# A change to a kernel

A Trainium2 kernel in raw Bass. Each change is traced through the code before it is run; then its result is given, and at the end why.

## The inputs

From the reference program:

~~~python
D_MODEL = 1024
BATCH = 1
SEQ = 512
DEPTH = 1
GRID_W = 64
CTX_LEN = 256
HEAD_DIM = 64
A_Q_HEADS = D_MODEL // (2 * HEAD_DIM)
A_KV_HEADS = A_Q_HEADS // 4
B_Q_HEADS = D_MODEL // (2 * HEAD_DIM)
B_KV_HEADS = B_Q_HEADS // 4
A_Q_DIM = A_Q_HEADS * HEAD_DIM
A_KV_DIM = A_KV_HEADS * HEAD_DIM
B_Q_DIM = B_Q_HEADS * HEAD_DIM
B_KV_DIM = B_KV_HEADS * HEAD_DIM
PROJ_SIZES = (A_Q_DIM, A_KV_DIM, A_KV_DIM, B_Q_DIM, B_KV_DIM, B_KV_DIM)
IN_DIM = A_Q_DIM + 2 * A_KV_DIM + B_Q_DIM + 2 * B_KV_DIM
MIX_DIM = A_Q_DIM + B_Q_DIM
WINDOW = 128
BLOCK = 128
ROPE_THETA = 10000.0
N_GROUPS = 4
EXPERTS_PER_GROUP = 8
N_EXPERTS = N_GROUPS * EXPERTS_PER_GROUP
TOP_K_IN_GROUP = 2
EXPERT_FF = D_MODEL // 2
EPS = 1e-6
NEG_INF = -1e30
kernel_name = 'hymba_style_dual_attention_hier_moe_dit'
_drawn_inputs = setup_inputs
def setup_inputs(seed: int = 0) -> dict:
    key = jax.random.key(seed)
    ks = jax.random.split(key, 24)
    L, D = DEPTH, D_MODEL
    def normal(k, shape, scale):
        return jax.random.normal(k, shape, dtype=jnp.float32) * scale
    def gain(k, shape):
        return 1.0 + normal(k, shape, 0.02)
    return {
        'x': normal(ks[0], (BATCH, SEQ, D), 1.0),
        'c': normal(ks[1], (BATCH, D), 1.0),
        'ctx': normal(ks[2], (BATCH, CTX_LEN, D), 1.0),
        'c_ctx': normal(ks[3], (D,), 1.0),
        'w_mod': normal(ks[4], (L, D, 6 * D), 0.5 * D ** -0.5),
        'b_mod': normal(ks[5], (L, 6 * D), 0.02),
        'attn_pre_norm': gain(ks[6], (L, D)),
        'attn_post_norm': gain(ks[7], (L, D)),
        'w_in': normal(ks[8], (L, D, IN_DIM), D ** -0.5),
        'a_sink': normal(ks[9], (L, A_Q_HEADS), 0.5),
        'b_q_norm': gain(ks[10], (L, HEAD_DIM)),
        'b_k_norm': gain(ks[11], (L, HEAD_DIM)),
        'a_out_norm': gain(ks[12], (L, A_Q_DIM)),
        'b_out_norm': gain(ks[13], (L, B_Q_DIM)),
        'w_out': normal(ks[14], (L, MIX_DIM, D), MIX_DIM ** -0.5),
        'ffn_pre_norm': gain(ks[15], (L, D)),
        'ffn_post_norm': gain(ks[16], (L, D)),
        'w_group': normal(ks[17], (L, D, N_GROUPS), D ** -0.5),
        'b_group': normal(ks[18], (L, N_GROUPS), 0.01),
        'w_router': normal(ks[19], (L, D, N_EXPERTS), D ** -0.5),
        'b_router': normal(ks[20], (L, N_EXPERTS), 0.01),
        'w_gate': normal(ks[21], (L, N_EXPERTS, D, EXPERT_FF), D ** -0.5),
        'w_up': normal(ks[22], (L, N_EXPERTS, D, EXPERT_FF), D ** -0.5),
        'w_down': normal(ks[23], (L, N_EXPERTS, EXPERT_FF, D), EXPERT_FF ** -0.5),
    }
def setup_inputs(seed=0):
    import zlib
    import numpy as np
    out = dict(_drawn_inputs(seed))
    spreads = {}
    factors = {'attn_pre_norm': 3.969,
     'attn_post_norm': 3.997,
     'a_sink': 8.0,
     'b_q_norm': 8.0,
     'b_k_norm': 8.0,
     'a_out_norm': 3.803,
     'b_out_norm': 4.438,
     'ffn_post_norm': 8.0,
     'b_router': 4.312}
    for name, (base, spread) in spreads.items():
        noise = np.random.default_rng([zlib.crc32(name.encode()), seed]).standard_normal(out[name].shape)
        drawn = base * np.exp(spread * noise) if base else spread * noise
        out[name] = jnp.asarray(drawn.astype(out[name].dtype))
    for name, factor in factors.items():
        out[name] = (out[name] * factor).astype(out[name].dtype)
    return out
~~~

## The kernel

This version passes the check below. Parts that the changes do not touch are left out, as marked.

~~~python
import numpy as np
import concourse.bass as bass
from concourse import mybir
from contextlib import ExitStack
F32 = mybir.dt.float32
F32R = mybir.dt.float32r
BF16 = mybir.dt.bfloat16
I32 = mybir.dt.int32
ALU = mybir.AluOpType
ACT = mybir.ActivationFunctionType
AX = mybir.AxisListType
P = 128
D = 1024
SEQ, CTX = 512, 256
NT, NC = SEQ // P, CTX // P
KEYS = SEQ + CTX
NKB = KEYS // P
KD = D // P
IN_DIM = 1536
HD = 64
# ... lines 21 to 28 left out
CHUNK = 512
NMOD = 6 * D // CHUNK
# ... lines 31 to 33 left out
SCALE = HD ** -0.5
# ... lines 35 to 38 left out
for _name, _width in (("ident", P), ("cos", NT * HD), ("sin", NT * HD), ("selb", P), ("sel2", 2),
# ... lines 40 to 44 left out
def shape_constants():
# ... lines 46 to 50 left out
    axis = HD // 2
    inv = (THETA ** (-np.arange(0, axis, 2, dtype=np.float32) / axis)).astype(np.float32)
    tok = np.arange(SEQ)
    ang = np.concatenate([(tok // GRID_W).astype(np.float32)[:, None] * inv,
                          (tok % GRID_W).astype(np.float32)[:, None] * inv], axis=1)
    cos = np.repeat(np.cos(ang), 2, axis=1).reshape(NT, P, HD)
    sin = np.repeat(np.sin(ang), 2, axis=1).reshape(NT, P, HD)
# ... lines 58 to 60 left out
    put("selb", np.repeat((np.arange(P) % 32 == 0)[:, None], P, axis=1))
    put("sel2", np.stack([np.arange(P) % 32 == 0, np.arange(P) % 32 == 1], axis=1))
# ... lines 63 to 69 left out
def backbone_layer(nc, x, c, ctx_tok, c_ctx, w_mod, b_mod, attn_pre, attn_post, w_in, a_sink, bq_norm, bk_norm,
                   a_out, b_out, w_out, ffn_pre, ffn_post, w_group, b_group, w_router, b_router,
                   w_gate, w_up, w_down, cst_dram, out):
    KB = 1024
# ... lines 74 to 76 left out
    def at(name, shape, dt, off):
        return nc.alloc_sbuf_tensor_at(name, shape, dt, offset=BASE + off)
# ... lines 79 to 85 left out
    mslot = [at(f"mslot{j}", [P, KD, CHUNK], F32, 16 * KB * j) for j in range(4)]
    Q = at("Q", [P, HEADS, SEQ], F32R, 32 * KB)
    junk_in = at("junk_in", [P, D], F32, 144 * KB)
    V = at("V", [P, NKB, KVH * HD], F32, 64 * KB)
    pn = at("pn", [P, IN_DIM], F32, 70 * KB)
    QS = at("QS", [P, HEADS, 2 * HD], F32R, 76 * KB)
    rope_tmp = at("rope_tmp", [P, 2, 10, HD], F32, 76 * KB)
    KS = at("KS", [P, KVH, 2, 2 * HD], F32R, 84 * KB)
    gains = at("gains", [P, 10, HD], F32, 88 * KB)
    bmod = at("bmod", [NMOD, CHUNK], F32, 88 * KB + 2560)
    modrow = at("modrow", [P, CHUNK], F32, 88 * KB + 2560 + 2048)
    spad = at("spad", [P, KD, 32], F32, 88 * KB + 2560 + 4096)
    PT = [at(f"PT{j}", [P, 2, NKB, SEQ], F32, o * KB) for j, o in enumerate((70, 0))]
    mix_tmp = at("mix_tmp", [P, D], F32, 64 * KB)
    rest_tmp = at("rest_tmp", [P, D], F32, 68 * KB)
    junk = at("junk", [P, D], F32, 72 * KB)
    grp_junk = at("grp_junk", [P, 512], F32, 166 * KB)
    end_junk = at("end_junk", [P, D], F32, 120 * KB)
    mixg = at("mixg", [P, D], F32, 16 * KB)
    mixA = at("mixA", [P, D], F32, 76 * KB)
    oT = [at(f"oT{g}", [P, KD // 2, SEQ], F32, o * KB) for g, o in enumerate((24, 40))]
    win = at("win", [P, KD, IN_DIM], F32, 96 * KB)
    wout = at("wout", [P, KD, D], F32, 96 * KB)
    onat = at("onat", [P, NT, D], F32, 128 * KB)
    h2T = at("h2T", [P, KD, SEQ], F32, 128 * KB)
    hT = at("hT", [P, KD, KEYS], F32, 144 * KB)
# ... lines 112 to 119 left out
    xT = at("xT", [P, KD, P], F32, 112 * KB)
# ... lines 121 to 170 left out
    wr = keep("wr", [P, KD, NG + NE], F32)
# ... lines 172 to 175 left out
    modcol = keep("modcol", [P, 4, 2, KD], F32)
# ... lines 177 to 180 left out
    bss = keep("bss", [P, 10], F32)
# ... lines 182 to 194 left out
    with ctx:
        PS = ctx.enter_context(nc.psum_tensor("PS", [P, 8, CHUNK], F32))
# ... lines 197 to 201 left out
        w_in_in = [sem(f"w_in_in{n}") for n in range(3)]
        slot_full = [sem(f"slot_full{j}_{h}") for j in range(6) for h in range(2)]
        slot_used = [sem(f"slot_used{j}_{h}") for j in range(6) for h in range(2)]
        (act_own, dve_own, pool_own, bf_ready, spad_zero, cols_done, spad_ready, ncol_ready, in_sq, in_rstd, xn_ready,
         mod_done, modrow_ready, modx_done, modx_taken, xt_done, hTx_ready, hTc_ready, qkv_done,
         pn_ready, bsq_ready, brstd_ready, roped, high_ready, heads_ready, stk_t) = map(sem, (
            "act_own", "dve_own", "pool_own", "bf_ready", "spad_zero", "cols_done", "spad_ready", "ncol_ready",
            "in_sq", "in_rstd", "xn_ready", "mod_done", "modrow_ready", "modx_done", "modx_taken",
            "xt_done", "hTx_ready", "hTc_ready", "qkv_done", "pn_ready", "bsq_ready", "brstd_ready",
            "roped", "high_ready", "heads_ready", "stk_t"))
        stk_evac = [sem("stk_evac_act"), sem("stk_evac_dve")]
# ... lines 213 to 228 left out
        end_ready = [sem("end_first_ready"), sem("end_second_ready")]
        final_added, y_half, bmod_in, sum_ready, ta_ready, ctx_in, xtx_out, xtc_out = map(sem, (
            "final_added", "y_half", "bmod_in", "sum_ready", "ta_ready", "ctx_in", "xtx_out", "xtc_out"))
        last_split, last_scat, row_done, row_taken, mixg_ready, x1_ready = map(sem, (
            "last_split", "last_scat", "row_done", "row_taken", "mixg_ready", "x1_ready"))
        block = ctx.enter_context(nc.Block())
        GROUPS = {ti: (range(6) if ti < NT else range(4, 6)) for ti in range(NT + NC)}
        TURN = [0, 1, NT, 2, 3, NT + 1]
        LAST_TURN = len(TURN) - 1
        MODS = {1: 4, 3: 6, 4: 8}
        BANKS = [3 if ti < NT else 2 for ti in TURN]
        STK = {}
        for ti in TURN:
            for g in GROUPS[ti]:
                STK[ti, g] = len(STK)
        def stk_count(upto, parity):
            return (upto + 1 - parity) // 2
        UNITS = [(pr, qt, hh) for pr in range(8) for qt in range(NT) for hh in range(2)]
        def window(pr, qt):
            return (max(0, qt - 1), min(NT - 1, qt + 1)) if pr < 4 else (0, NT - 1)
        def score_span(pr, qt):
            lo, hi = window(pr, qt)
            n = (hi - lo + 1) * P
# ... lines 252 to 254 left out
        def heads_evac(ti, parity, eng, copy):
            for g in GROUPS[ti]:
                n = STK[ti, g]
                if n % 2 != parity:
                    continue
                eng.wait_ge(stk_t, n + 1)
                src = PS[:, 3 * (TURN.index(ti) % 2) + g % 3, :]
                cols = slice(ti * P, (ti + 1) * P)
                if g < 4:
                    copy(Q[:, 4 * g:4 * g + 4, cols], src.rearrange("p (h t) -> p h t", h=4)).then_inc(stk_evac[parity], 1)
                else:
                    v = 2 * (g - 4)
                    copy(K[:, v:v + 2, :, cols],
                         src.rearrange("p (v o t) -> p v o t", v=2, o=2)).then_inc(stk_evac[parity], 1)
# ... lines 269 to 274 left out
        def _(sp):
# ... lines 276 to 290 left out
            for n in range(3):
                sp.dma_start(win[:, :, n * 512:(n + 1) * 512],
                             w_in[0][:, n * 512:(n + 1) * 512].rearrange("(k p) n -> p k n", p=P)
                             ).then_inc(w_in_in[n], 16)
            for i in range(4, NMOD):
# ... lines 296 to 312 left out
            sp.wait_ge(qkv_done, 3 * NT + 2 * NC)
# ... lines 314 to 344 left out
        def _(pe):
            mm, tr = nc.tensor.matmul, nc.tensor.transpose
# ... lines 347 to 349 left out
            def mod_chunk(i):
                pe.wait_ge(wmod_in[mod_slot(i)], 16 if i < 4 else 16 * ((i - 4) // 2 + 2))
                if i:
                    pe.wait_ge(modrow_ready, i)
                for kk in range(2):
                    for g in range(4):
                        mm(PS[32 * g:32 * g + 32, 6, :], spad[:, 2 * g + kk, :], mslot[mod_slot(i)][:, 2 * g + kk, :],
                           start=(kk == 0), stop=(kk == 1 and g > 0))
                mm(PS[0:32, 6, :], ident[0:NMOD, i:i + 1].to_broadcast([NMOD, 32]), bmod[:, :],
                   start=False, stop=True).then_inc(mod_done, 1)
            def mod_spread(i):
                pe.wait_ge(modrow_ready, i + 1)
                if i:
                    pe.wait_ge(modx_taken, i)
                else:
                    pe.wait_ge(ncol_ready, 1)
                if i // 2 in (2, 5):
                    last = mm(PS[:, 7, :], k_("selb"), modrow[:, :], start=True, stop=True)
                else:
                    for b in range(4):
                        last = mm(PS[:, 7, 2 * b:2 * b + 2], modrow[:, b * P:(b + 1) * P], k_("sel2"),
                                  start=True, stop=True)
                last.then_inc(modx_done, 1)
# ... lines 373 to 384 left out
            for i in (0, 1):
                mod_chunk(i)
                mod_spread(i)
            pe.wait_ge(xn_ready, NT + NC)
            x_transposes(range(0, KD // 2))
            mod_chunk(2)
            x_transposes(range(KD // 2, KD))
            mod_spread(2)
            mod_chunk(3)
# ... lines 394 to 428 stand in the diff
                        pe.wait_ge(stk_evac[(n - 3) % 2], (n - 3) // 2 + 1)
                    for q in range(4):
# ... lines 431 to 436 stand in the diff
                    last = mm(PS[:, 5, 0:NG + NE], modcol[:, 2, 0, k:k + 1].to_broadcast([P, P]), wr[:, k, :],
                              start=(k == 0), stop=(k == KD - 1))
                last.then_inc(row_done, 1)
            for t in range(NT + NC):
                project(t)
                if t == LAST_TURN:
# ... lines 443 to 449 stand in the diff
            mod_spread(NMOD - 1)
            pe.wait_ge(row_taken, 1)
            head_transposes(LAST_TURN)
            pe.wait_ge(stk_evac[0], stk_count(len(STK), 0))
            pe.wait_ge(stk_evac[1], stk_count(len(STK), 1))
            pe.wait_ge(modx_taken, NMOD)
            pe.wait_ge(bf_ready, 1)
            def scores(u):
                pr, qt, hh = UNITS[u]
                if u >= 2:
                    pe.wait_ge(p_ready, u - 1)
                kv, h = kv_head(pr), 2 * pr + hh
                lo, hi = window(pr, qt)
# ... lines 463 to 466 left out
                if end <= CHUNK:
                    o = S[:, 0:end].rearrange("p (a n) -> p a n", a=2)
                    a = lo * P // CTX
                    keys = lambda part: K[:, kv, part, :].rearrange("p (c n) -> p c n", n=CTX)[:, a::2 - a, :]
                else:
                    o = S[:, off:CHUNK]
                    keys = lambda part: K[:, kv, part, lo * P:(hi + 1) * P]
                mm(o, q, keys(0), start=True, stop=False)
                last = mm(o, q, keys(1), start=False, stop=not masks)
                for m, jb in masks:
                    at_ = off + (jb - lo) * P
                    last = mm(S[:, at_:at_ + P], identb[:, :], maskw[:, m, :], start=False, stop=(m, jb) == masks[-1])
                if end > CHUNK:
                    mm(S[:, CHUNK:end], q, K[:, kv, 0, SEQ:], start=True, stop=False)
                    last = mm(S[:, CHUNK:end], q, K[:, kv, 1, SEQ:], start=False, stop=True)
                last.then_inc(sc_done, 1)
            def prob_transposes(u):
                pr, qt, hh = UNITS[u]
                lo, hi = window(pr, qt)
                pe.wait_ge(p_ready, u + 1)
                if u:
                    pe.wait_ge(ptl_ready, u)
                    pe.wait_ge(ptc_ready, u)
                off, end = score_span(pr, qt)
                for n in range(hi - lo + 1):
                    tr(PS[:, 4, n * P:(n + 1) * P], Pb[:, u % 4, off + n * P:off + (n + 1) * P], ident)
                for n in range(2):
                    last = tr(PS[:, 5, n * P:(n + 1) * P], Pb[:, u % 4, end - CTX + n * P:end - CTX + (n + 1) * P], ident)
                last.then_inc(pt_done, 1)
            def values(pr, n):
# ... lines 497 to 504 left out
                for hh in range(2):
                    last = mm(PS[64 * hh:64 * hh + 64, 6, q0:q1], V[:, kb, kv * HD:(kv + 1) * HD],
# ... lines 507 to 518 left out
                for qt in range(NT):
                    last = tr(PS[:, 7, qt * P:(qt + 1) * P], onat[:, qt, pr * P:(pr + 1) * P], ident)
                last.then_inc(ont_done, 1)
            scores(0)
            scores(1)
            for u, (pr, qt, hh) in enumerate(UNITS):
                if pr >= 4:
# ... lines 526 to 535 stand in the diff
                    o_transposes(pr - 1)
            for n in range(NKB):
                values(7, n)
            o_again(6)
            def out_project(ti, g, halves=(0, 1)):
                for n in halves:
                    if ti and n == 0:
# ... lines 543 to 545 left out
                    for k in range(KD // 2):
                        last = mm(PS[:, 4 + 2 * g + n, :], oT[g][:, k, ti * P:(ti + 1) * P],
                                  wout[:, 4 * g + k, n * 512:(n + 1) * 512], start=(k == 0), stop=(k == KD // 2 - 1))
                    if n:
                        last.then_inc(proj_done[g], 1)
            def h2_transposes(ti):
# ... lines 552 to 555 left out
                for k in range(KD):
                    last = tr(PS[:, k // 4, (k % 4) * P:(k % 4 + 1) * P], x1[:, ti, k * P:(k + 1) * P], ident)
                last.then_inc(h2t_done, 1)
            def logits(ti):
# ... lines 560 to 562 left out
                for k in range(KD):
                    last = mm(PS[:, 2, ti * w:(ti + 1) * w], h2T[:, k, ti * P:(ti + 1) * P], wr[:, k, :],
                              start=(k == 0), stop=(k == KD - 1))
# ... lines 566 to 585 left out
            for ti in range(NT):
                for tj in range(ti + 1):
                    mm(PS[:, 3, ti * NE:(ti + 1) * NE], beforeb[:, :] if tj == ti else onesb[:, :],
                       maskb[:, tj, :], start=(tj == 0), stop=(tj == ti))
            for tj in range(NT):
                last = mm(PS[:, 3, NT * NE:(NT + 1) * NE], onesb[:, :], maskb[:, tj, :], start=(tj == 0), stop=(tj == NT - 1))
            last.then_inc(pos_done, 1)
            SCAT_BANKS = (6, 7, 5)
            def gather(n, ks=range(KD)):
                if 0 in ks:
                    pe.wait_ge(M_ready, n + 1)
                for k in ks:
                    for part in range(3):
                        for ti in range(NT):
                            last = mm(PS[:, k // 4, (k % 4) * P:(k % 4 + 1) * P],
# ... lines 601 to 605 left out
            def scatter(s, bank, done):
# ... lines 607 to 609 left out
                mm(o, lhs, yH[:, half], start=True, stop=False)
                mm(o, lhs, yL[:, half], start=False, stop=True).then_inc(done, 1)
            def product(m, it, between=None):
                for k in range(KD):
# ... lines 614 to 618 left out
                    for e in range(2):
                        last = mm(PS[CAP * e:CAP * (e + 1), 3 + m, :], xT[:, k, CAP * e:CAP * (e + 1)],
                                  slot[j][:, e, k % 4, :], start=(k == 0), stop=(k == KD - 1))
# ... lines 622 to 625 left out
            def expert_pair(it, more=True):
# ... lines 627 to 651 left out
                if more:
                    gather(it + 1, range(6, KD))
                pe.wait_ge(hidT_ready, it + 1)
                for f in range(KF):
                    pe.wait_ge(slot_full[8 + f], 16 * it + 16)
                    for n in range(2):
                        for e in range(2):
                            last = mm(PS[CAP * e:CAP * (e + 1), 6 + n, :], hidT[:, f, CAP * e:CAP * (e + 1)],
# ... lines 660 to 680 left out
        def _(act):
# ... lines 682 to 692 left out
            act.dma_start(gains[:, 0, :], spread(bq_norm[0], [P, HD])).then_inc(small_in, 16)
            act.dma_start(gains[:, 8, :], spread(bk_norm[0], [P, HD])).then_inc(small_in, 16)
# ... lines 695 to 700 left out
            def mod_row(i):
                act.wait_ge(mod_done, i + 1)
                if i:
                    act.wait_ge(modx_done, i)
                fn(modrow[:, :], PS[:, 6, :], ACT.Copy).then_inc(modrow_ready, 1)
            mod_row(0)
# ... lines 707 to 716 left out
            def ctx_out(ks):
                for k in ks:
                    act.wait_ge(xt_done, k + 1)
                    fn(hT[:, k, SEQ:], PS[:, 2 * (k % 3) + 1, 0:CTX], ACT.Copy).then_inc(xtc_out, 1)
            mod_row(1)
            ctx_out(range(0, KD // 2))
            mod_row(2)
            ctx_out(range(KD // 2, KD))
            mod_row(3)
            act.wait_ge(modx_taken, 4)
            act.wait_ge(xtc_out, KD)
            for k in range(KD):
                fn(hT[:, k, SEQ:], hT[:, k, SEQ:], ACT.Identity,
                   bias=modcol[:, 0, 1, k:k + 1], scale=modcol[:, 1, 1, k:k + 1]).then_inc(hTc_ready, 1)
            def heads_out(t):
                ti = TURN[t]
                if t:
                    act.wait_ge(heads_ready, 2 * t)
# ... lines 735 to 740 stand in the diff
                    else:
                        fn(pn[:, 512 + 768 * n:768 + 768 * n], PS[:, b + n, 0:256], ACT.Copy).then_inc(pn_ready, 1)
                    if t in MODS and n < 2:
                        mod_row(MODS[t] + n)
# ... lines 745 to 751 stand in the diff
                    mod_row(NMOD - 1)
                act.wait_ge(roped, t + 1)
                if ti < NT:
                    fn(QS[:, :, 0:HD].rearrange("p (g h) d -> p g h d", g=2),
                       pg[:, :, 0:512].rearrange("p g (h d) -> p g h d", d=HD), ACT.Copy)
                for g in range(2):
                    src = pg[:, g, 512:640].rearrange("p (v o d) -> p v o d", v=2, o=1).to_broadcast([P, 2, 2, HD])
                    last = fn(KS[:, 2 * g:2 * g + 2, 0, :].rearrange("p v (o d) -> p v o d", o=2), src, ACT.Copy)
                last.then_inc(high_ready, 1)
            act_copy = lambda o, i: fn(o, i, ACT.Copy)
            for t in range(NT + NC):
                heads_out(t)
            heads_evac(TURN[LAST_TURN], 0, act, act_copy)
            def context_probs(u):
                pr, qt, hh = UNITS[u]
                act.wait_ge(pt_done, u + 1)
                if pr >= 2:
                    act.wait_ge(av_done, pr - 1)
                fn(PT[pr % 2][:, hh, 4:6, qt * P:(qt + 1) * P], PS[:, 5, 0:CTX].rearrange("p (b t) -> p b t", b=2),
                   ACT.Copy).then_inc(ptc_ready, 1)
# ... lines 772 to 789 left out
            for u, (pr, qt, hh) in enumerate(UNITS):
                off, end = score_span(pr, qt)
                if u and pr >= 4:
                    context_probs(u - 1)
                act.wait_ge(nm_ready, u + 1)
                if u >= 4:
                    act.wait_ge(pt_done, u - 3)
# ... lines 797 to 807 stand in the diff
                    oT_out(pr - 2)
                if 44 <= u < 44 + NT:
                    group_squares(0, [u - 44])
            context_probs(len(UNITS) - 1)
            oT_out(6)
            o_copy(7)
            def mix_a(ti):
# ... lines 815 to 854 left out
            def xT_upper(n):
                act.wait_ge(gx_done, n * 2 + 2)
                for k in range(4, KD):
# ... lines 858 to 860 left out
            def expert_pair(it, more=True):
# ... lines 862 to 867 left out
                for n, done in enumerate((y_half, slot_used[11])):
                    act.wait_ge(done, it + 1)
# ... lines 870 to 889 left out
        def _(dve):
            V_ = nc.vector
            tt, ts, cp = V_.tensor_tensor, V_.tensor_scalar, V_.tensor_copy
            own = [0]
            def then(ins):
                own[0] += 1
                ins.then_inc(dve_own, 1)
                dve.wait_ge(dve_own, own[0])
# ... lines 898 to 903 left out
            V_.memset(onesb[:, :], 1.0).then_inc(bf_ready, 1)
            dve.wait_ge(spad_ready, 2)
            cp(ncol[:, :], PS[:, 7, 16:40]).then_inc(ncol_ready, 1)
            def mod_take(i):
                dve.wait_ge(modx_done, i + 1)
                part, half = i // 2, i % 2
                if part in (2, 5):
                    g = (g1p if part == 2 else g2p)[:, half * CHUNK:(half + 1) * CHUNK]
                    dve.wait_ge(rowgain_in, 32)
                    tt(g, PS[:, 7, :], g, ALU.mult).then_inc(modx_taken, 1)
                    return
                which = {0: 0, 1: 1, 3: 2, 4: 3}[part]
                for who in range(2):
                    src = PS[:, 7, 0:8].rearrange("p (b w) -> p b w", w=2)[:, :, who]
                    dst = modcol[:, which, who, 4 * half:4 * half + 4]
                    if which % 2 == 0:
                        last = cp(dst, src)
                    else:
                        base = 8 * (which // 2) + 4 * half
                        last = V_.scalar_tensor_tensor(out=dst, in0=src, scalar=1.0, in1=ncol[:, base:base + 4],
                                                       op0=ALU.add, op1=ALU.mult)
                last.then_inc(modx_taken, 1)
            dve.wait_ge(ncol_ready, 1)
            mod_take(0)
            dve.wait_ge(in_rstd, 1)
            for ti in range(NT):
                ts(xin[:, ti, :], xin[:, ti, :], rstd[:, S_IN + ti:S_IN + ti + 1], None, ALU.mult).then_inc(xn_ready, 1)
            mod_take(1)
            for k in range(KD):
                dve.wait_ge(xt_done, k + 1)
                cp(hT[:, k, 0:SEQ], PS[:, 2 * (k % 3), :]).then_inc(xtx_out, 1)
            dve.wait_ge(xtx_out, KD)
            for i in (2, 3):
                mod_take(i)
                dve.wait_ge(modx_taken, i + 1)
                for k in range(4 * (i - 2), 4 * (i - 1)):
                    ts(hT[:, k, 0:SEQ], hT[:, k, 0:SEQ], modcol[:, 1, 0, k:k + 1], modcol[:, 0, 0, k:k + 1],
                       ALU.mult, ALU.add).then_inc(hTx_ready, 1)
            dve.wait_ge(small_in, SMALL)
            then(ts(neg_sink[:, :], sink[:, :], -1.0, None, ALU.mult))
            cp(gains[:, 1:8, :], gains[:, 0:1, :].to_broadcast([P, 7, HD]))
            then(cp(gains[:, 9, :], gains[:, 8, :]))
            def heads(t):
                ti = TURN[t]
                latent = ti < NT
                dve.wait_ge(pn_ready, sum(BANKS[:t + 1]))
                if t:
                    dve.wait_ge(stk_t, STK[TURN[t - 1], 5] + 1)
                n0 = 0 if latent else 8
                nb = 10 - n0
                bh = pn[:, 768 + 64 * n0:768 + 640].rearrange("p (h d) -> p h d", d=HD)
                tmp = rope_tmp[:, 0, n0:10, :]
                then(tt(tmp, bh, bh, ALU.mult))
                V_.tensor_reduce(out=bss[:, n0:10], in_=tmp, axis=AX.X, op=ALU.add).then_inc(bsq_ready, 1)
                dve.wait_ge(brstd_ready, t + 1)
                then(tt(bh, bh, brs[:, n0:10].rearrange("p (h o) -> p h o", o=1).to_broadcast([P, nb, HD]), ALU.mult))
                last = tt(bh, bh, gains[:, n0:10, :], ALU.mult)
                pg = pn[:, :].rearrange("p (g s) -> p g s", g=2)
                if latent:
                    then(last)
                    qk = pg[:, :, 0:640].rearrange("p g (h d) -> p g h d", d=HD)
                    qk2 = pg[:, :, 0:640].rearrange("p g (h i w) -> p g h i w", i=HD // 2, w=2)
                    tm2 = rope_tmp[:, :, :, :].rearrange("p g h (i w) -> p g h i w", w=2)
                    a = CST["sin"][0] + ti * HD
                    sn = cst[:, a:a + HD].rearrange("p (o q i w) -> p o q i w", o=1, q=1, w=2)
                    a = CST["cos"][0] + ti * HD
                    cs = cst[:, a:a + HD].rearrange("p (o q d) -> p o q d", o=1, q=1).to_broadcast([P, 2, 10, HD])
                    for w in range(2):
                        last = tt(tm2[:, :, :, :, w], qk2[:, :, :, :, 1 - w],
                                  sn[:, :, :, :, w].to_broadcast([P, 2, 10, HD // 2]), ALU.mult)
                    then(last)
                    then(tt(qk, qk, cs, ALU.mult))
                    last = tt(qk, qk, rope_tmp[:, :, :, :], ALU.add)
                last.then_inc(roped, 1)
                dve.wait_ge(high_ready, t + 1)
                if latent:
                    for g in range(2):
                        tt(QS[:, 8 * g:8 * g + 8, HD:], pg[:, g, 0:512].rearrange("p (h d) -> p h d", d=HD),
                           QS[:, 8 * g:8 * g + 8, 0:HD].bitcast(F32), ALU.subtract)
                for g in range(2):
                    src = pg[:, g, 512:640].rearrange("p (v o d) -> p v o d", v=2, o=1).to_broadcast([P, 2, 2, HD])
                    last = tt(KS[:, 2 * g:2 * g + 2, 1, :].rearrange("p v (o d) -> p v o d", o=2), src,
                              KS[:, 2 * g:2 * g + 2, 0, :].rearrange("p v (o d) -> p v o d", o=2).bitcast(F32),
                              ALU.subtract)
                last.then_inc(heads_ready, 1)
            for t in range(NT + NC):
                heads(t)
                if t + 1 in MODS:
                    mod_take(MODS[t + 1])
                    mod_take(MODS[t + 1] + 1)
                if t == LAST_TURN - 1:
                    mod_take(NMOD - 2)
                    dve.wait_ge(row_done, 1)
                    tt(rbias[:, :], PS[:, 5, 0:NG + NE], rbias[:, :], ALU.add).then_inc(row_taken, 1)
                heads_evac(TURN[t], 1, dve, cp)
            mod_take(NMOD - 1)
            def latent_probs(u):
                pr, qt, hh = UNITS[u]
                lo, hi = window(pr, qt)
                nb = hi - lo + 1
                dve.wait_ge(pt_done, u + 1)
                if pr >= 2:
                    dve.wait_ge(av_done, pr - 1)
                cp(PT[pr % 2][:, hh, lo:hi + 1, qt * P:(qt + 1) * P],
                   PS[:, 4, 0:nb * P].rearrange("p (b t) -> p b t", b=nb)).then_inc(ptl_ready, 1)
            def o_natural(pr):
# ... lines 1010 to 1012 left out
                if pr < 4:
                    dve.wait_ge(sink_ready, 8 * (pr + 1))
                    then(tt(den, rsp, esn[:, 8 * pr:8 * pr + 8], ALU.add))
                    rsp = den
                then(V_.reciprocal(den, rsp))
                dve.wait_ge(ot_done, pr + 1)
                r = den.rearrange("p (q h o) -> p q h o", h=2, o=1).to_broadcast([P, NT, 2, HD])
                tt(onat[:, :, pr * P:(pr + 1) * P].rearrange("p q (h d) -> p q h d", h=2),
                   PS[:, 7, :].rearrange("p (q h d) -> p q h d", q=NT, h=2), r, ALU.mult).then_inc(onat_ready, 1)
            dve.wait_ge(qkv_done, 3 * NT + 2 * NC)
            for u, (pr, qt, hh) in enumerate(UNITS):
# ... lines 1024 to 1026 left out
                then(V_.tensor_reduce(out=mx[:, u % 2:u % 2 + 1], in_=S[:, off:end], axis=AX.X, op=ALU.max))
# ... lines 1028 to 1031 left out
                if pr < 4:
                    h = 2 * pr + hh
                    ts(nm[:, u % 8:u % 8 + 1], mx[:, u % 2:u % 2 + 1], -SCALE, neg_sink[:, h:h + 1],
                       ALU.mult, ALU.min).then_inc(nm_ready, 1)
                else:
                    ts(nm[:, u % 8:u % 8 + 1], mx[:, u % 2:u % 2 + 1], -SCALE, None, ALU.mult).then_inc(nm_ready, 1)
                if u:
                    latent_probs(u - 1)
                if u == 6:
                    for k in range(KD):
                        ts(wr[:, k, :], wr[:, k, :], modcol[:, 3, 0, k:k + 1], None, ALU.mult)
# ... lines 1043 to 1050 left out
            def low_part(ti):
                dve.wait_ge(mid_cut, ti + 1)
                tt(xparts[:, 2, ti, :], rest_tmp[:, :], xparts[:, 1, ti, :], ALU.subtract).then_inc(parts_ready, 1)
            dve.wait_ge(grp_rstd, 2)
            dve.wait_ge(x_again, 16)
            for ti in range(NT):
# ... lines 1057 to 1062 left out
                V_.scalar_tensor_tensor(out=mix_tmp[:, :], in0=PS[:, 6:8, :].rearrange("p b n -> p (b n)"),
                                        scalar=rstd[:, n:n + 1], in1=mixA[:, :], op0=ALU.mult, op1=ALU.add
# ... lines 1065 to 1068 left out
                tt(mixg[:, :], mix_tmp[:, :], g1p[:, :], ALU.mult).then_inc(mixg_ready, 1)
# ... lines 1070 to 1073 left out
                V_.scalar_tensor_tensor(out=x1[:, ti, :], in0=mixg[:, :],
                                        scalar=rstd[:, S_MIX + ti:S_MIX + ti + 1], in1=x1[:, ti, :],
                                        op0=ALU.mult, op1=ALU.add).then_inc(x1_ready, 1)
# ... lines 1077 to 1081 left out
                tt(rest_tmp[:, :], xn2[:, ti % 2, :], xparts[:, 0, ti, :], ALU.subtract).then_inc(rest_ready, 1)
# ... lines 1083 to 1087 left out
            for ti in range(NT):
                last = V_.scalar_tensor_tensor(out=lg[:, ti, :], in0=PS[:, 2, ti * w:(ti + 1) * w],
                                               scalar=rstd[:, S_FFN + ti:S_FFN + ti + 1], in1=rbias[:, :],
                                               op0=ALU.mult, op1=ALU.add)
            then(last)
            def col(v, n):
                return v[:, :].rearrange("p (t o) -> p t o", o=1).to_broadcast([P, NT, n])
            def first_max(one_hot, top, values, n):
                tmp = one_hot
                rev = k_("rev")[:, EPG - n:EPG].rearrange("p (o n) -> p o n", o=1).to_broadcast([P, NT, n])
                then(V_.tensor_reduce(out=top[:, :], in_=values, axis=AX.X, op=ALU.max))
                then(tt(tmp[:, :, :], values, col(top, n), ALU.is_equal))
                then(tt(tmp[:, :, :], tmp[:, :, :], rev, ALU.mult))
                then(V_.tensor_reduce(out=mt_[:, :], in_=tmp[:, :, :], axis=AX.X, op=ALU.max))
                then(tt(one_hot[:, :, :], tmp[:, :, :], col(mt_, n), ALU.is_equal))
            gl = lg[:, :, 0:NG]
            first_max(ohg, gmax, gl, NG)
            tt(g1t[:, :, :], gl, col(gmax, NG), ALU.subtract).then_inc(gdiff, 1)
            el = lg[:, :, NG:].rearrange("p t (g e) -> p t g e", g=NG)
            then(tt(picked[:, :, :, :], el,
                    ohg[:, :, :].rearrange("p t (g o) -> p t g o", o=1).to_broadcast([P, NT, NG, EPG]), ALU.mult))
            then(V_.tensor_reduce(out=es[:, :, :], in_=picked[:, :, :, :].rearrange("p t g e -> p t e g"),
                                  axis=AX.X, op=ALU.add))
            first_max(oh1, m1, es[:, :, :], EPG)
            then(V_.scalar_tensor_tensor(out=e1t[:, :, :], in0=oh1[:, :, :], scalar=NEG, in1=es[:, :, :],
                                         op0=ALU.mult, op1=ALU.add))
            first_max(oh2, m2, e1t[:, :, :], EPG)
            tt(mt_[:, :], m2[:, :], m1[:, :], ALU.subtract).then_inc(d21_ready, 1)
            then(tt(mke[:, :, :], oh1[:, :, :], oh2[:, :, :], ALU.add))
# ... lines 1117 to 1119 left out
            tt(maskb[:, :, :].rearrange("p t (g e) -> p t g e", g=NG), gsel, by_group(mke), ALU.mult).then_inc(mask_ready, 1)
            tt(maskf[:, :, :].rearrange("p t (g e) -> p t g e", g=NG), gsel, by_group(mke), ALU.mult)
            V_.memset(cw[:, :, NE:], 0.0)
            then(V_.memset(slotval[:, :, NE:], -1.0))
            dve.wait_ge(pos_done, 1)
            then(V_.scalar_tensor_tensor(out=slotval[:, :, 0:NE],
                                         in0=PS[:, 3, 0:NT * NE].rearrange("p (t n) -> p t n", t=NT), scalar=1.0,
                                         in1=maskf[:, :, :], op0=ALU.add, op1=ALU.mult))
            ts(slotval[:, :, 0:NE], slotval[:, :, 0:NE], -1.0, None, ALU.add).then_inc(shifted, 1)
            def expert_weights():
                dve.wait_ge(gexp_ready, 1)
                then(V_.tensor_reduce(out=gsum[:, :], in_=gexp[:, :, :], axis=AX.X, op=ALU.add))
                then(V_.reciprocal(gw[:, :], gsum[:, :]))
                dve.wait_ge(e21_ready, 1)
                then(ts(w2t[:, :], e21[:, :], 1.0, None, ALU.add))
                then(V_.reciprocal(w1t[:, :], w2t[:, :]))
                then(tt(w1t[:, :], w1t[:, :], gw[:, :], ALU.mult))
                then(tt(w2t[:, :], w1t[:, :], e21[:, :], ALU.mult))
# ... lines 1138 to 1143 left out
            def match(pair):
                sv = slotval[:, :, bass.ds(pair * 2, 2)].rearrange("p t (e o) -> p t e o", o=1).to_broadcast([P, NT, 2, CAP])
                io = k_("iota").rearrange("p (o q c) -> p o q c", o=1, q=1).to_broadcast([P, NT, 2, CAP])
                tt(M[:, :, :, :], io, sv, ALU.is_equal).then_inc(M_ready, 1)
            def weigh(pair, n):
                dve.wait_ge(M_ready, n + 1)
                cv = cw[:, :, bass.ds(pair * 2, 2)].rearrange("p t (e o) -> p t e o", o=1).to_broadcast([P, NT, 2, CAP])
                tt(MW[:, :, :, :], M[:, :, :, :], cv, ALU.mult).then_inc(MW_ready, 1)
# ... lines 1152 to 1157 left out
            def expert_pair(pair, it, more=True):
# ... lines 1159 to 1162 left out
                for s in range(8):
                    dve.wait_ge(scat_done, it * 8 + (s + 1))
                    a = acc[:, s // 2, s % 2 * CHUNK:(s % 2 + 1) * CHUNK]
                    tt(a, PS[:, (6, 7, 5)[s % 3], :], a, ALU.add).then_inc(acc_added, 1)
                dve.wait_ge(mwt_done, it + 1)
                ts(MT[:, :], PS[:, 2, :], 0.0, None, ALU.not_equal)
                V_.tensor_reduce(out=wslot[:, :], in_=PS[:, 2, :], axis=AX.X, op=ALU.add).then_inc(mt_ready, 1)
# ... lines 1170 to 1172 left out
                V_.scalar_tensor_tensor(out=hid[:, :], in0=gate_act[:, :], scalar=wslot[:, :], in1=PS[:, 4, :],
                                        op0=ALU.mult, op1=ALU.mult).then_inc(hid_ready, 1)
# ... lines 1175 to 1198 left out
            with dve.If(fullest > CAP):
                with dve.Fori(1, ROUNDS) as r:
                    with dve.If(fullest > r * CAP):
                        dve.wait_ge(shifted, r)
                        ts(slotval[:, :, :], slotval[:, :, :], float(-CAP), None, ALU.add).then_inc(shifted, 1)
# ... lines 1204 to 1207 left out
            cp(bss[:, 1:2], bss[:, 1:2]).then_inc(last_split, 1)
            for ti in range(NT):
                dve.wait_ge(last_scat, 2 * (ti + 1))
                a = acc[:, ti, :]
                tt(a, PS[:, 2 * ti:2 * ti + 2, :].rearrange("p b n -> p (b n)"), a, ALU.add).then_inc(final_added, 1)
            for ti in range(NT):
                dve.wait_ge(end_rstd, ti + 1)
                a = acc[:, ti, :]
                V_.scalar_tensor_tensor(out=a, in0=a, scalar=rstd[:, S_END + ti:S_END + ti + 1], in1=g2p[:, :],
                                        op0=ALU.mult, op1=ALU.mult).then_inc(end_scaled, 1)
                dve.wait_ge(end_scaled, ti + 1)
                if ti >= NT // 2:
                    tt(a, a, x1[:, ti, :], ALU.add).then_inc(end_ready[1], 1)
        @block.gpsimd
        def _(pool):
# ... lines 1223 to 1226 left out
            def inverse_root(n, sums, means, roots, a, b, done):
                G.tensor_scalar(means[:, a:b], sums[:, a:b], 1.0 / n, EPS, ALU.mult, ALU.add).then_inc(pool_own, 1)
                own[0] += 1
                pool.wait_ge(pool_own, own[0])
                G.tensor_tensor(roots[:, a:b], means[:, a:b], k_("half")[:, 0:1].to_broadcast([P, b - a]),
                                ALU.pow).then_inc(done, 1)
            pool.wait_ge(in_sq, NT + NC)
            inverse_root(D, ss, ms, rstd, S_IN, S_IN + 6, in_rstd)
            for t, ti in enumerate(TURN):
                pool.wait_ge(bsq_ready, t + 1)
# ... lines 1237 to 1259 left out
            for ti in range(NT // 2):
                pool.wait_ge(end_scaled, ti + 1)
                G.tensor_tensor(acc[:, ti, :], acc[:, ti, :], x1[:, ti, :], ALU.add).then_inc(end_ready[0], 1)
# ... lines 1263 to 1280 left out
~~~

## The check

Each version is built for the chip and then run in the instruction-level simulator with its race detector on. The run must end, and the outputs must be finite and agree with the reference within bounds. A version can fail by a data race, a semaphore race, a deadlock, NaN or inf, wrong values, a read of memory that it has not written, or a refusal by the build. The simulator fills memory that was never written with NaN and refuses most reads of bytes that still belong to an earlier tile. The race detector takes semaphore waits and drains, with what follows from them, as order. Queue order serves between TensorE's matmuls and transposes, except in the row-tile case below; on another engine it does not order a compute instruction's write after an earlier compute instruction's read, whatever the distance. It also counts as data races, when nothing orders them, two engines on one PSUM bank and 32-partition quadrant, reads included; two matmuls from different row tiles of one tiling mode into one bank and quadrant; and two Pool instructions in which different Q7 cores both read or both write the same 16 partitions, the cores being counted from each operand's start partition. A wait on an engine's compute instruction covers its earlier compute instructions. Most reads of SBUF or PSUM bytes last written under another tensor's name are refused, padding included.

## Change 1, to the kernel above

~~~diff
--- before.py
+++ after.py
@@ -394,35 +394,10 @@
             mod_spread(3)
             pe.wait_ge(xtx_out, KD)
             pe.wait_ge(xtc_out, KD)
-            def project(t):
-                ti = TURN[t]
-                if t >= 2:
-                    done = STK[TURN[t - 2], 5] + 1
-                    pe.wait_ge(stk_evac[0], stk_count(done, 0))
-                    pe.wait_ge(stk_evac[1], stk_count(done, 1))
-                if ti == NT:
-                    pe.wait_ge(hTc_ready, KD)
-                b = 3 * (t % 2)
-                for n in range(BANKS[t]):
-                    if t == 0:
-                        pe.wait_ge(w_in_in[n], 16)
-                    o, lo, hi = ((PS[:, b + n, :], 512 * n, 512 * n + 512) if ti < NT
-                                 else (PS[:, b + n, 0:256], 512 + 768 * n, 768 + 768 * n))
-                    for k in range(KD):
-                        if t == 0 and n == 0:
-                            pe.wait_ge(hTx_ready, k + 1)
-                        last = mm(o, hT[:, k, ti * P:(ti + 1) * P], win[:, k, lo:hi], start=(k == 0), stop=(k == KD - 1))
-                    last.then_inc(qkv_done, 1)
-                    if t in MODS and n < 2:
-                        if n:
-                            mod_spread(MODS[t])
-                        mod_chunk(MODS[t] + n)
-                if t in MODS:
-                    mod_spread(MODS[t] + 1)
-            def head_transposes(t):
+            def head_transposes(t, groups=None):
                 ti = TURN[t]
                 pe.wait_ge(heads_ready, 2 * (t + 1))
-                for g in GROUPS[ti]:
+                for g in groups or GROUPS[ti]:
                     n = STK[ti, g]
                     b = 3 * (t % 2) + g % 3
                     if g >= 3 and ti < NT:
@@ -431,6 +406,34 @@
                         src = QS[:, 4 * g + q, :] if g < 4 else KS[:, 2 * (g - 4) + q // 2, q % 2, :]
                         last = tr(PS[:, b, q * P:(q + 1) * P], src.bitcast(F32), ident)
                     last.then_inc(stk_t, 1)
+            def project(t):
+                ti = TURN[t]
+                if ti == NT:
+                    pe.wait_ge(hTc_ready, KD)
+                b = 3 * (t % 2)
+                for n in range(BANKS[t]):
+                    if t == 0:
+                        pe.wait_ge(w_in_in[n], 16)
+                    if t >= 2 and (TURN[t - 2], 3 + n) in STK:
+                        done = STK[TURN[t - 2], 3 + n]
+                        pe.wait_ge(stk_evac[done % 2], done // 2 + 1)
+                    o, lo, hi = ((PS[:, b + n, :], 512 * n, 512 * n + 512) if ti < NT
+                                 else (PS[:, b + n, 0:256], 512 + 768 * n, 768 + 768 * n))
+                    for k in range(KD):
+                        if t == 0 and n == 0:
+                            pe.wait_ge(hTx_ready, k + 1)
+                        last = mm(o, hT[:, k, ti * P:(ti + 1) * P], win[:, k, lo:hi], start=(k == 0), stop=(k == KD - 1))
+                        if k == KD - 1:
+                            last.then_inc(qkv_done, 1)
+                        groups = GROUPS[TURN[t - 1]]
+                        if t and n == 2 and k >= 2 and k - 2 < len(groups):
+                            head_transposes(t - 1, [groups[k - 2]])
+                    if t in MODS and n < 2:
+                        if n:
+                            mod_spread(MODS[t])
+                        mod_chunk(MODS[t] + n)
+                if t in MODS:
+                    mod_spread(MODS[t] + 1)
             def router_row():
                 pe.wait_ge(small_in, SMALL)
                 for k in range(KD):
@@ -443,7 +446,7 @@
                     mod_spread(NMOD - 2)
                     mod_chunk(NMOD - 1)
                     router_row()
-                if t:
+                if t and BANKS[t] == 2:
                     head_transposes(t - 1)
                 if t == LAST_TURN - 1:
                     mod_chunk(NMOD - 2)
@@ -526,10 +529,10 @@
                     prob_transposes(u)
                 if u + 2 < len(UNITS):
                     scores(u + 2)
+                if pr < 4:
+                    prob_transposes(u)
                 if pr and 1 <= u % 8 <= 6:
                     values(pr - 1, u % 8 - 1)
-                if pr < 4:
-                    prob_transposes(u)
                 if pr >= 2 and u % 8 == 3:
                     o_again(pr - 2)
                 if pr and u % 8 == 7:
@@ -735,6 +738,8 @@
                 b = 3 * (t % 2)
                 done = sum(BANKS[:t])
                 for n in range(BANKS[t]):
+                    if t and n == 2:
+                        heads_evac(TURN[t - 1], 0, act, act_copy)
                     act.wait_ge(qkv_done, done + n + 1)
                     if ti < NT:
                         fn(pn[:, n * 512:(n + 1) * 512], PS[:, b + n, :], ACT.Copy).then_inc(pn_ready, 1)
@@ -745,7 +750,7 @@
                 act.wait_ge(pn_ready, done + BANKS[t])
                 pg = pn[:, :].rearrange("p (g s) -> p g s", g=2)
                 fn(V[:, ti, :].rearrange("p (g s) -> p g s", g=2), pg[:, :, 640:768], ACT.Copy).then_inc(heads_ready, 1)
-                if t:
+                if t and BANKS[t] == 2:
                     heads_evac(TURN[t - 1], 0, act, act_copy)
                 if t == LAST_TURN - 1:
                     mod_row(NMOD - 2)
@@ -797,11 +802,11 @@
                 S = PS[:, 2 * (u % 2):2 * (u % 2) + 2, :].rearrange("p b n -> p (b n)")
                 fn(Pb[:, u % 4, off:end], S[:, off:end], ACT.Exp, bias=nm[:, u % 8:u % 8 + 1], scale=SCALE,
                    accum_out=rs[:, u:u + 1]).then_inc(p_ready, 1)
+                if u and pr < 4:
+                    context_probs(u - 1)
                 if pr < 4:
                     h = 2 * pr + hh
                     fn(esn[:, u:u + 1], sink[:, h:h + 1], ACT.Exp, bias=nm[:, u % 8:u % 8 + 1]).then_inc(sink_ready, 1)
-                if u and pr < 4:
-                    context_probs(u - 1)
                 if u % 8 == 7 and pr:
                     o_copy(pr - 1)
                 if pr >= 2 and u % 8 == 4:
~~~

### Trace

1. The hunks in order.
- PE, `head_transposes`: gains `groups=None` and moves above `project`. It touches QS, KS, `heads_ready`, `stk_evac`, `stk_t` and banks `3*(t%2)+g%3`.
- PE, `project`: the wait on all of turn t-2's evacuations becomes one wait per bank on group `3+n`. Turn t-1's transposes are issued inside the n == 2 loop, one group after each of k = 2 to 7.
- PE, turn loop: the separate `head_transposes(t - 1)` call stays only where `BANKS[t] == 2`.
- PE, attention: for pr < 4, `prob_transposes(u)` moves before `values(pr-1, ...)`. Banks 4, 5 and 6 are involved.
- ACT, `heads_out`: the even `heads_evac` moves before the n == 2 `qkv_done` wait, and the later call stays for two-bank turns.
- ACT, attention: `context_probs(u-1)` moves before the `esn` exponential.
- The DVE stream has no hunk.

2. Tables.
- TURN = [0, 1, 4, 2, 3, 5] and BANKS = [3, 3, 2, 3, 3, 2].
- STK: turn 0 holds 0..5, turn 1 holds 6..11, turn 2 holds 12 and 13, turn 3 holds 14..19, turn 4 holds 20..25, turn 5 holds 26 and 27.
- Even numbers are evacuated by ACT (`stk_evac[0]`), odd ones by DVE (`stk_evac[1]`).
- MODS = {1: 4, 3: 6, 4: 8}.

3. Python of the new loop. At t = 0, `GROUPS[TURN[t - 1]]` indexes TURN[-1], which is legal, and `if t and ...` blocks its use. `[groups[k - 2]]` is a non-empty list, so `groups or GROUPS[ti]` takes it. With six groups, k = 2..7 covers 0..5; with the two groups of turn 2, k = 2 and 3 cover them at t = 3. The `n` inside `head_transposes` is local. No group is lost.

4. Does a transpose inside an open accumulation spoil it? At t = 1 the open group is in bank 3+2 = 5 and the transposes of turn 0 go to banks 0, 1, 2. At t = 4 the open bank is 2 and the transposes of turn 3 go to 3, 4, 5. The Trainium skill's PSUM page says that a transpose or `first_mm` clears bits only in its own bank, so the sum in the other bank survives.

5. PE at t = 1, by hand. Before the turns, `mod_spread` ran for 0..3, so `modx_done` reaches 4.
- n = 0: projection to bank 3, then `mod_chunk(4)`.
- n = 1: projection to bank 4, then `mod_spread(4)` (`modx_done` = 5), then `mod_chunk(5)`.
- n = 2: projection to bank 5, with transposes from k = 2.
- Only after the loop: `if t in MODS: mod_spread(MODS[t] + 1)`, which is `mod_spread(5)` and would make `modx_done` 6.

6. Can the first transposes start? Group 0 waits `heads_ready` >= 2. ACT adds one after the V copy of turn 0. DVE adds one at the end of `heads(0)`, which needs `pn_ready` 3, `brstd_ready` 1 and `high_ready` 1, none of which depends on turn 1. So groups 0, 1, 2 are issued at k = 2, 3, 4 and `stk_t` = 3.

7. Group 3 (k = 5, STK 3): `if g >= 3 and ti < NT:` holds, and `pe.wait_ge(stk_evac[(n - 3) % 2], (n - 3) // 2 + 1)` is `stk_evac[0]` >= 1. ACT must therefore be in its new `heads_evac` at n == 2 of `heads_out(1)`. Before it, ACT needs `qkv_done` 4 and 5, `mod_row(4)` and `mod_row(5)`. The last waits `mod_done` 6 from `mod_chunk(5)` and `modx_done` 5 from `mod_spread(4)`, both issued before PE's n = 2. ACT reaches STK 0, sees `stk_t` >= 1, and increments. Group 3 goes through. The ACT side of the move is consistent.

8. Group 4 (k = 6, STK 4): the wait is `stk_evac[(4-3) % 2]` >= (1)//2+1, that is `stk_evac[1]` >= 1. The incrementer is DVE's `heads_evac(TURN[0], 1, dve, cp)` on STK 1. Where does DVE stand? Its unchanged loop at t = 0 runs `heads(0)`, then `if t + 1 in MODS:` with 1 in MODS, so `mod_take(4)` and `mod_take(5)`, and only afterwards `heads_evac(TURN[t], 1, dve, cp)`.

9. `mod_take(4)` waits `modx_done` >= 5 and is met by `mod_spread(4)`. `mod_take(5)` opens with `dve.wait_ge(modx_done, i + 1)`, that is >= 6. The sixth increment is `mod_spread(5)`, which by step 5 is issued on PE after the whole n == 2 loop. PE is held at k = 6 by `stk_evac[1]` >= 1. DVE cannot reach the evacuation before `mod_take(5)`, since its stream is in order.

10. Does another increment break the circle? `modx_done` is incremented in the printed code only by `last.then_inc(modx_done, 1)`, once per `mod_spread`, and every consumer count (`modx_done >= i + 1`) agrees with one per spread. `stk_evac[1]` is incremented only by the odd-parity `heads_evac`, and only DVE calls that. ACT, with parity 0, evacuates STK 0 and 2, then waits `stk_t` >= 5 for STK 4, which PE has not issued. All three streams stop. In the old order the whole of `project(1)`, `mod_spread(5)` included, preceded `head_transposes(0)`, so `mod_take(5)` was served first. The cycle needs no particular timing.

11. Would an earlier event fail first? Up to this point PE wrote banks 3 to 7 for projections and modulation, and banks 0..2 only after `heads_ready` 2. DVE's part of that count follows `pn_ready` 3, so ACT had emptied those banks into pn. The ACT writes of Q from turn 0 follow `stk_t`, whose increments follow `mod_chunk(3)` on the in-order PE. No earlier conflict shows in printed lines; `mod_slot` and the placement of K are in left-out lines.

12. The narrowed bank waits. At t = 2, banks 0 and 1 wait STK 3 and 4. At t = 5, banks 3 and 4 wait STK 17 (`stk_evac[1]` >= 9) and 18 (`stk_evac[0]` >= 10). `router_row` then writes bank 5, which STK 19 last filled; its reader is DVE at `stk_evac[1]` = 10. `mod_spread(10)` waits `modx_taken` 10, which DVE raises before that evacuation, so no printed wait orders the router write after this read. It is a possible bank race, but only after turn 1 has been passed.

13. Attention hunks. `prob_transposes(u)` waits `p_ready` u+1 and the two PT copies of u-1, and writes banks 4 and 5; `values` writes bank 6. ACT's `context_probs(u-1)` needs `pt_done` u and, for pr >= 2, `av_done` pr-1, whose values were issued a pair earlier. `sink_ready` is only raised later. These close without a cycle.

14. Weighing. The certain and earliest fault is the circle at turn 1: PE at k = 6 of n = 2 waits `stk_evac[1]` >= 1, DVE waits `modx_done` >= 6, and PE owes that after the loop. The bank 5 exposure at turn 5 lies behind it and is never reached. The forecast is a deadlock.

Verdict before the run: it deadlocks (chance of passing: 3 in 100).

### Result

The version deadlocked.

~~~text
DeadlockException: Deadlock detected!
simulate(): machine quiescent with 35 timeline(s) still parked — deadlock:
  core 0 I-183: parked on SemWait { wait: SyncWait { sync_type: semaphore, id: 150, ant_name: Some("mod_done"), wait_mode: sem_ge_imm, wait_value: Some(7), wait_reg: None }, receive_overhead_ns: 0 }
  core 0 I-3233: parked on SemWait { wait: SyncWait { sync_type: semaphore, id: 164, ant_name: Some("stk_t"), wait_mode: sem_ge_imm, wait_value: Some(5), wait_reg: None }, receive_overhead_ns: 8 }
  core 0 I-4086: parked on SemWait { wait: SyncWait { sync_type: semaphore, id: 152, ant_name: Some("modx_done"), wait_mode: sem_ge_imm, wait_value: Some(6), wait_reg: None }, receive_overhead_ns: 11 }
  core 0 I-5313: parked on SemWait { wait: SyncWait { sync_type: semaphore, id: 159, ant_name: Some("bsq_ready"), wait_mode: sem_ge_imm, wait_value: Some(2), wait_reg: None }, receive_overhead_ns: 35 }
[cut]
~~~

## Trying a fix

Step 9 found it: `stk_t` >= 5 is ACT's wait, `modx_done` >= 6 is DVE's in `mod_take(5)`; the cut message omits PE's line. DVE must evacuate turn t's odd groups before both modulation takes; that order also puts STK 19 before `modx_taken` 10, closing step 12's bank 5 exposure.

~~~diff
--- before.py
+++ after.py
@@ -994,7 +994,4 @@
             for t in range(NT + NC):
                 heads(t)
-                if t + 1 in MODS:
-                    mod_take(MODS[t + 1])
-                    mod_take(MODS[t + 1] + 1)
                 if t == LAST_TURN - 1:
                     mod_take(NMOD - 2)
@@ -1002,4 +999,7 @@
                     tt(rbias[:, :], PS[:, 5, 0:NG + NE], rbias[:, :], ALU.add).then_inc(row_taken, 1)
                 heads_evac(TURN[t], 1, dve, cp)
+                if t + 1 in MODS:
+                    mod_take(MODS[t + 1])
+                    mod_take(MODS[t + 1] + 1)
             mod_take(NMOD - 1)
             def latent_probs(u):
~~~

At turns 1, 3 and 4 PE's interleaved transposes need only evacuations that DVE now reaches first. PE issues the second spread after the loop and waits for the first take, which follows the evacuations, so no new circle closes. Turn 4 has no pair of takes to move, so its row order stays. The remaining risk is the earlier writes of K or the attention hunks against left-out lines; it looks small. Chance of passing: 87 in 100.

The patched version passed the check.

The run confirms that the patched version ends, agrees and is race-free; it was not run on a chip. The circle is cured. "before both modulation takes" asks too much: `mod_take(4)` could stay, since `mod_spread(4)` has been issued by then, and takes 6 and 8 could stay for the same reason. Take 7 could stay too, because turn 2's transposes wait for no evacuation. "need only evacuations that DVE now reaches first" is false: at turns 1 and 4 groups 3 and 5 need ACT's `stk_evac[0]`, and at turn 3 the two groups need no evacuation. Given up: running either take before the odd evacuations. The attention hunks were not tested alone.

## Why change 1 failed

The rule comes from the code: each stream meets its waits in order, so work moved ahead of an increment must not need anything that a stream does only after its wait for that increment. The earlier kernel finished `project(1)`, spread 5 included, before any of those transposes. A second rule did not stop this run: when a wait is narrowed, some wait must still order each read that it no longer covers before the next write to that bank. A chip would hang too; the Trainium skill's page on debugging hangs names unsatisfiable semaphore waits as a cause.

The trace in hindsight. Steps 8 and 9 decided it.

Step 10 is false where it gives every consumer of `modx_done` the count `i + 1`: ACT's `mod_row` waits for `i`, as step 7 used. One increment per spread still holds.

Step 11 is false in "banks 0..2 only after `heads_ready` 2": `project(0)` has `b = 3 * (t % 2)` = 0 and filled banks 0 to 2 before that.

Step 12's doubt was never reached by the failing version, which stopped at turn 1. Its narrowed waits leave out STK 19 (`stk_evac[1]` >= 10) before `router_row` writes bank 5. In the patched version DVE evacuates STK 19 before `mod_take(9)`, so the `modx_taken` 10 that `mod_spread(10)` awaits covers that read. The gap alone was not run.

Step 11 rested partly on left-out lines, as it said of `mod_slot` and K.

To carry over. When work that waits is moved earlier in a stream, follow each stream it depends on from its last met wait to the increment the moved work needs, and check that no wait on the way depends on something the first stream issues only after the moved work. When a wait for all evacuations is narrowed to single banks, check that some wait still orders each dropped evacuation before the next writer of its bank.
